# A change to a kernel

A Trainium2 kernel in raw Bass. Each change is traced through the code before it is run; then its result is given, and at the end why.

## The inputs

From the reference program:

~~~python
D_MODEL = 1024
BATCH = 1
SEQ = 512
DEPTH = 2
GRID_W = 64
CTX_LEN = 256
EPS = 1e-6
ROPE_BASE = 10000.0
Q_BLOCK = 128
NEG_INF = -1e30
A_HEADS = 4
A_NOPE = 128
A_ROPE = 64
A_V = 128
A_Q_RANK = 256
A_KV_RANK = 128
B_HEADS = 8
B_KV_HEADS = 2
B_HD = 64
WINDOW = 128
C_HEADS = 4
C_DK = 64
C_DV = 128
C_DECAY_RANK = 16
C_DECAY_TEMP = 16.0
C_CHUNK = 64
D_HEADS = 4
D_KV_HEADS = 2
D_HD = 128
N_BRANCH = 4
BRANCH_W = 512
D_FF = 4 * D_MODEL
A_COLS = A_Q_RANK + A_KV_RANK + A_ROPE
B_COLS = (B_HEADS + 2 * B_KV_HEADS) * B_HD
C_COLS = 2 * C_HEADS * C_DK + 2 * C_HEADS * C_DV + 2 * C_DECAY_RANK
D_COLS = (D_HEADS + 2 * D_KV_HEADS) * D_HD
GATE_COLS = N_BRANCH * D_MODEL
IN_SPLITS = (A_COLS, B_COLS, C_COLS, D_COLS, GATE_COLS)
IN_COLS = A_COLS + B_COLS + C_COLS + D_COLS + GATE_COLS
kernel_name = 'hybrid_parallel_mixer_flow_block'
_drawn_inputs = setup_inputs
def setup_inputs(seed: int = 0) -> dict:
    key = jax.random.key(seed)
    ks = jax.random.split(key, 24)
    f32 = jnp.float32
    L, D = DEPTH, D_MODEL
    def nrm(k, shape, scale):
        return jax.random.normal(k, shape, f32) * scale
    def gain(k, shape):
        return 1.0 + 0.05 * jax.random.normal(k, shape, f32)
    return {
        'x': nrm(ks[0], (BATCH, SEQ, D), 1.0),
        'c': nrm(ks[1], (BATCH, D), 1.0),
        'ctx': nrm(ks[2], (BATCH, CTX_LEN, D), 1.0),
        'c_ctx': nrm(ks[3], (D,), 1.0),
        'ada_w': nrm(ks[4], (L, D, 6 * D), 0.5 * D ** -0.5),
        'ada_b': nrm(ks[5], (L, 6 * D), 0.01),
        'norm1_w': gain(ks[6], (L, D)),
        'norm2_w': gain(ks[7], (L, D)),
        'w_in': nrm(ks[8], (L, D, IN_COLS), D ** -0.5),
        'mla_q_norm_w': gain(ks[9], (L, A_Q_RANK)),
        'mla_w_uq': nrm(ks[10], (L, A_Q_RANK, A_HEADS * (A_NOPE + A_ROPE)), A_Q_RANK ** -0.5),
        'mla_kv_norm_w': gain(ks[11], (L, A_KV_RANK)),
        'mla_w_ukv': nrm(ks[12], (L, A_KV_RANK, A_HEADS * (A_NOPE + A_V)), A_KV_RANK ** -0.5),
        'swa_sink': nrm(ks[13], (L, B_HEADS), 1.0),
        'gla_w_decay': nrm(ks[14], (L, 2, C_DECAY_RANK, C_HEADS * C_DK), C_DECAY_RANK ** -0.5),
        'gla_b_decay': nrm(ks[15], (L, 2, C_HEADS * C_DK), 0.01),
        'gla_norm_w': gain(ks[16], (L, C_DV)),
        'gqa_q_norm_w': gain(ks[17], (L, D_HD)),
        'gqa_k_norm_w': gain(ks[18], (L, D_HD)),
        'w_branch': nrm(ks[19], (L, N_BRANCH, BRANCH_W, D), BRANCH_W ** -0.5),
        'w_o': nrm(ks[20], (L, D, D), D ** -0.5),
        'mlp_w1': nrm(ks[21], (L, D, D_FF), D ** -0.5),
        'mlp_w2': nrm(ks[22], (L, D_FF, D), D_FF ** -0.5),
        'final_norm_w': gain(ks[23], (D,)),
    }
def setup_inputs(seed=0):
    import zlib
    import numpy as np
    out = dict(_drawn_inputs(seed))
    spreads = {}
    factors = {'norm1_w': 3.5,
     'mla_q_norm_w': 8.0,
     'mla_kv_norm_w': 8.0,
     'swa_sink': 64.0,
     'gla_b_decay': 8.0,
     'gla_norm_w': 7.152,
     'gqa_q_norm_w': 8.0,
     'gqa_k_norm_w': 8.0}
    for name, (base, spread) in spreads.items():
        noise = np.random.default_rng([zlib.crc32(name.encode()), seed]).standard_normal(out[name].shape)
        drawn = base * np.exp(spread * noise) if base else spread * noise
        out[name] = __import__('jax').numpy.asarray(drawn.astype(out[name].dtype))
    for name, factor in factors.items():
        out[name] = (out[name] * factor).astype(out[name].dtype)
    return out
~~~

## The kernel

This version passes the check below. Parts that the changes do not touch are left out, as marked.

~~~python
import numpy as np
import concourse.bass as bass
from concourse import mybir
from contextlib import ExitStack, contextmanager
P = 128
D_MODEL, SEQ, CTX, DEPTH, GRID_W = 1024, 512, 256, 2, 64
T = SEQ + CTX
KT = D_MODEL // P
NB, LB = T // P, SEQ // P
EPS, ROPE_BASE, NEG_INF = 1e-6, 10000.0, -1e30
A_HEADS, A_NOPE, A_ROPE, A_V, A_Q_RANK, A_KV_RANK = 4, 128, 64, 128, 256, 128
B_HEADS, B_KV, B_HD, WINDOW = 8, 2, 64, 128
# ... lines 13 to 15 left out
N_BRANCH, BRANCH_W, D_FF = 4, 512, 4096
# ... lines 17 to 28 left out
BRANCHES = "CABD"
# ... lines 30 to 34 left out
N_GATE = N_BRANCH * KT
MOD_SHIFT1, MOD_SCALE1, MOD_GATE1, MOD_SHIFT2, MOD_SCALE2, MOD_GATE2 = (KT * n for n in range(6))
PROJ = {
    "C": [("r", h) for h in range(4)] + [("misc", 0), ("q", 0), ("q", 1), ("k", 0), ("k", 1)] + [("v", h) for h in range(4)],
    "A": [("ckv", 0), ("cq", 0), ("cq", 1)],
    "B": [("k", 0)] + [("q", j) for j in range(4)] + [("v", 0)],
# ... lines 41 to 46 stand in the diff
               {"C": LEVEL_GATES + 5 * WHOLE_GATES[1], "A": 2, "B": 5, "D": 3})
FIRST_GATE = [{b: sum(n_gates[a] for a in BRANCHES[:n]) for n, b in enumerate(BRANCHES)} for n_gates in LATER_GATES]
COL, N_COLS = {}, 0
for _name, _n in (("ada_b", ADA_TILES), ("norm1", KT), ("norm2", KT), ("final", KT), ("a_q", 2), ("a_kv", 1),
                  ("c_norm", 1), ("d_q", 1), ("d_k", 1), ("c_bias", C_HEADS), ("sink", B_HEADS)):
    COL[_name] = N_COLS
    N_COLS += _n
class Signal:
    def __init__(self, sem, unit=1, half=False, credit=0):
        self.sem, self.unit, self.half, self.credit = sem, unit, half, credit
class Counts:
# ... lines 58 to 61 left out
    def next(self, sig, n=1):
        if self.turn is None:
            self.taken[sig] = self.taken.get(sig, 0) + n
            return self.taken[sig] * sig.unit + sig.credit
        self.body[sig] = self.body.get(sig, 0) + n
        first = (self.taken.get(sig, 0) + self.body[sig]) * sig.unit + sig.credit
        return self.turn * (self.per_turn(sig) * sig.unit) + first
# ... lines 69 to 91 left out
    def next(self, slot, sig):
        free = self.last(slot)
        self.declared[sig] = self.declared.get(sig, 0) + 1
        self.held[slot] = (sig.sem, self.declared[sig] + sig.credit)
        return free
    def job_before_last(self, counts, x, sig):
        before = self.declared.get(sig, 0) + sig.credit - 1 + x
# ... lines 99 to 103 left out
def build(nc, w_ada, w8, w_gate, w_merge, xT, cvec, cols_d, small_d, wdec_d, tabs_d, const_d, glamask_d, winmask_d, out):
# ... lines 105 to 107 left out
    with ctx:
# ... lines 109 to 117 left out
        R_X, R_H, R_M, R_Y, R_S = 0, KT, 3 * KT, 4 * KT, 5 * KT
        X = rows("X", R_X, KT)
        Hh, Hl = rows("Hh", R_H, KT, f32r), rows("Hl", R_H + KT, KT, f32r)
        Mh, Ml = rows("Mh", R_H, KT, f32r), rows("Ml", R_H + KT, KT, f32r)
        M = rows("M", R_M, KT)
# ... lines 123 to 184 left out
        slot = [ctx.enter_context(nc.psum_tensor(f"slot{k}", [P, 1024], f32)) for k in range(4)]
# ... lines 186 to 191 left out
        g_kept = nc.dram_tensor("g_kept", [N_GATE, P, T], f32, kind="Internal").ap()
        cs_kept = nc.dram_tensor("cs_kept", [2, P, KT], f32, kind="Internal").ap()
        x_kept = nc.dram_tensor("x_kept", [P, KT, T], f32, kind="Internal").ap()
        def sig(name, **kw):
            return Signal(ctx.enter_context(nc.semaphore(name)), **kw)
        raw_full = [sig(f"raw_full{k}", unit=16, half=True) for k in range(2)]
        ada_full = [sig(f"ada_full{k}", unit=16, half=True) for k in range(2)]
        ada_first_full = [sig(f"ada_first_full{c}", unit=16) for c in range(FIRST_PIECES)]
        x_first = [sig(f"x_first{k}", unit=16) for k in range(2)]
        masks_in = sig("masks_in", unit=16)
        a_high, a_low = sig("a_high"), sig("a_low")
        split_high, split_low, masks_split = sig("split_high"), sig("split_low"), sig("masks_split")
        ada_g_full = [sig(f"ada_g_full{k}", unit=16) for k in range(2)]
        ada_read, ada_summed = sig("ada_read"), sig("ada_summed")
        cs_packed, cs_saved, cs_back = sig("cs_packed"), sig("cs_saved", unit=16), sig("cs_back", unit=16)
        high_done, low_done = sig("high_done"), sig("low_done")
        job_done = sig("job_done")
        logits_copied, logits_saved = sig("logits_copied"), sig("logits_saved", unit=16)
        logits_back = [sig(f"logits_back{k}", unit=16) for k in range(2)]
        part_done, ada_g_copied, column_ready, column_read = sig("part_done"), sig("ada_g_copied"), sig("column_ready"), sig("column_read")
        gate_ready, z_read = sig("gate_ready"), sig("z_read")
# ... lines 213 to 219 stand in the diff
        mod_read, gain_ready = sig("mod_read"), sig("gain_ready")
        x_squared, part_summed = sig("x_squared"), sig("part_summed")
        squared, sum_done, ln_read, rstd_ready = sig("squared"), sig("sum_done"), sig("ln_read"), sig("rstd_ready")
        scaled, h_high, h_ready, x_updated = sig("scaled"), sig("h_high"), sig("h_ready"), sig("x_updated")
# ... lines 224 to 234 left out
        merged, m_high, m_low = sig("merged"), sig("m_high"), sig("m_low")
# ... lines 236 to 244 left out
        def col(layer, name, k=0):
            return cols[:, layer, COL[name] + k:COL[name] + k + 1]
        COPIES = {b: sum({"r": 0, "v": 2}.get(kind, 1) for kind, _ in PROJ[b]) for b in BRANCHES}
        B_SPLITS = sum(kind != "v" for kind, _ in PROJ["B"])
        COPIES["A"] += A_HEADS + A_HEADS // 2 + A_HEADS + NB
        OTHER_COPIES = sum(COPIES[b] for b in BRANCHES[1:])
# ... lines 251 to 339 left out
        for sizes, n_gates in zip(SIZES, LATER_GATES):
            for b in BRANCHES:
# ... lines 342 to 350 left out
        def _(sp):
            def tile(src, dst, full, p, size):
                sp.dma_start(dst[p][:, 0:size, :], src).then_inc(full[p].sem, 16)
            for dst, src in ((cv[:, :], cvec), (cols[:, :, :], cols_d), (ident_all[:, :], const_d)):
                sp.dma_start(dst, src).then_inc(consts_in.sem, 16)
            for k in range(2):
                half = slice(k * KT // 2, (k + 1) * KT // 2)
                sp.dma_start(X[:, half, :], xT[:, half, :]).then_inc(x_first[k].sem, 16)
            jobs = at8 = merges = kept = outs = 0
            def weights(src, size):
# ... lines 361 to 363 left out
                tile(src, raw, raw_full, jobs % 2, size)
# ... lines 365 to 370 left out
            def keep_logits(layer, end):
                nonlocal kept
                nq = queries(layer)
                while kept < end:
                    sp.wait_ge(logits_copied.sem, 2 * N_GATE + kept + 1 if layer else 2 * kept + 2)
                    sp.dma_start(g_kept[kept][:, 0:nq], logits_out[:, 0:nq]).then_inc(logits_saved.sem, 16)
                    kept += 1
            def bring_logits(layer, g, x):
# ... lines 379 to 381 left out
                sp.wait_ge(logits_saved.sem, 16 * (layer * N_GATE + g + x + 1))
                if x >= 2:
                    sp.wait_ge(gate_ready.sem, merges - 1)
                sp.dma_start(logits_in[x % 2][:, 0:nq], g_kept[g + x][:, 0:nq]).then_inc(logits_back[x % 2].sem, 16)
            for c in range(FIRST_PIECES):
# ... lines 387 to 389 left out
                for a in range(2):
                    src = w_ada[a * KT + 2 * c:a * KT + 2 * c + 2].rearrange("t p k n -> p t k n")
                    sp.dma_start(ada_first[c][:, 2 * a:2 * a + 2, :, :], src).then_inc(ada_first_full[c].sem, 16)
            for layer in range(DEPTH):
                gate_jobs, kept = [], 0
                for b in BRANCHES:
# ... lines 396 to 401 left out
                    for j in range(LATER_GATES[layer][b]):
                        keep_logits(layer, sum(j <= jobs - 4 for j in gate_jobs))
                        gate_jobs.append(jobs)
                        weights(w_gate[layer * N_GATE + len(gate_jobs) - 1], KT)
                        if j > 0:
                            ada_tile(layer, len(gate_jobs) - 2)
                    first = BRANCHES.index(b) * KT
                    for x in range(KT + 1):
                        keep_logits(layer, sum(j <= jobs - 4 for j in gate_jobs))
                        if x < KT:
                            weights(w_merge[layer * N_GATE + first + x], BK)
# ... lines 413 to 421 left out
            for k in range(KT):
                sp.wait_ge(out_ready.sem, k + 1)
                sp.dma_start(out[:, k, :], M[:, k, 0:SEQ]).then_inc(out_saved.sem, 16)
            sp.wait_ge(out_saved.sem, 16 * KT)
        @block.gpsimd
        def _(pool):
# ... lines 428 to 440 left out
            for layer in range(DEPTH):
                nq = queries(layer)
                if layer == 0:
                    for dst, src in ((glamask[:, :, :], glamask_d), (winmask[:, :, :], winmask_d)):
                        pool.dma_start(dst, src).then_inc(masks_in.sem, 16)
                else:
                    pool.wait_ge(ff_read.sem, w.next(ff_read, 2 * FF_GROUPS * KT))
                    pool.dma_start(x_kept, X[:, :, :]).then_inc(x_saved.sem, 16)
                    pool.wait_ge(x_saved.sem, w.next(x_saved))
                tables("C", layer)
                for b, after in zip(BRANCHES, BRANCHES[1:] + "M"):
                    if b == "C":
                        pool.wait_ge(copied.sem, w.next(copied, COPIES["C"] + (OTHER_COPIES if layer else 0)))
                        for h in range(C_HEADS):
                            for n, m in enumerate(LEVELS):
                                if n >= 2:
                                    pool.wait_ge(lvl_done.sem, w.next(lvl_done, 2 if n == 3 else 1))
                                elif h > 0:
# ... lines 459 to 465 left out
                    if after != "M":
# ... lines 467 to 469 left out
                            for side in range(2):
                                pool.dma_start(cs_kept[side], cs[:, side * KT:(side + 1) * KT]).then_inc(cs_saved.sem, 16)
                    else:
                        if layer == 0:
# ... lines 474 to 482 stand in the diff
            w, slots = Counts(pe), Slots(init_done)
            jobs = [0]
            parts_done = [0]
            def mm(dst, lhsT, rhs, start=True, stop=True):
# ... lines 487 to 505 left out
            def first_modulation(c):
# ... lines 507 to 509 left out
                for k in range(KT):
                    strip = slice(32 * (k % 4), 32 * (k % 4 + 1))
# ... lines 512 to 539 left out
            def modulation_in(dst, full, tile):
                pe.wait_ge(full.sem, w.next(full))
                for k in range(KT):
                    strip = slice(32 * (k % 4), 32 * (k % 4 + 1))
                    last = mm(dst[strip, :], cs_wide[:, k, :], tile[:, k, :], start=k < 4, stop=k >= 4)
                last.then_inc(ada_read.sem, 1)
            def ones_sum(where, src, n, release, first=True, last=True):
                if first:
                    pe.wait_ge(*slots.next(where, release))
                for lo, hi in chunks(n):
                    ins = mm(slot[where][:, lo:hi], ones[:, :], src[:, lo:hi], start=first, stop=last)
# ... lines 551 to 621 left out
            def last_column():
                mm(later_cols, mod_g_t[(N_GATE - 1) % 2][:, :], sel).then_inc(column_ready.sem, 1)
# ... lines 624 to 628 left out
            def transposes(where, dst, src, blocks, release):
                pe.wait_ge(*slots.next(where, release))
                for n in range(blocks):
                    last = pe.transpose(dst[:, n * P:(n + 1) * P], src[:, n * P:(n + 1) * P], ident[:, :])
                return last
            def rotate(where, src):
                pe.wait_ge(*slots.next(where, rot_read))
                mm(slot[where][:, 0:SEQ], rot_t, src[:, 0:SEQ]).then_inc(rot_done.sem, 1)
            def chain_rotate(bank, src, parts=P):
                pe.wait_ge(*slots.next(("rotated", bank), rot_read))
                mm(ROTATED_A[bank][0:parts, :], rot_t[0:parts, 0:parts], src[0:parts, 0:SEQ]).then_inc(rot_done.sem, 1)
# ... lines 640 to 644 left out
            def project(branch, nq):
                plan = PROJ[branch]
                for n in range(len(plan) + 1):
                    if n < len(plan):
# ... lines 649 to 654 left out
                        elif branch != "C" or n != 1:
# ... lines 656 to 667 left out
                    elif branch == "B":
                        pe.wait_ge(copied.sem, slots.declared[copied] - 1)
                        rotate(beside, rotated(branch, kind, j))
                    elif branch == "D":
                        pe.wait_ge(squared.sem, w.next(squared))
                        ones_sum(beside, SQ["D"][(n - 1) % 2], nq if kind == "q" else T, ln_read).then_inc(sum_done.sem, 1)
                    elif branch == "A":
# ... lines 675 to 682 left out
            def branch_c(layer, nq):
# ... lines 684 to 687 left out
                def output(h):
# ... lines 689 to 691 left out
                    for c in range(nc_q):
                        s = slice(c * P, (c + 1) * P)
# ... lines 694 to 701 left out
                for h in range(C_HEADS):
# ... lines 703 to 708 left out
                    for n in range(len(LEVELS) + 1):
# ... lines 710 to 724 left out
                        for c in range(LB):
                            s = slice(c * P, (c + 1) * P)
                            last = mm(level_at[where][:, s], left[:, s], right[:, s])
                        if nq == T:
# ... lines 729 to 731 left out
                            for c in range(LB, NB):
                                s, d = slice(c * P, (c + 1) * P), slice((c - LB) * P, (c - LB + 1) * P)
# ... lines 734 to 738 left out
                        if n == 0:
                            pe.wait_ge(*slots.next("c1", state_ready))
                            pe.wait_ge(kt_copied.sem, w.next(kt_copied))
                            for c in range(NB):
                                s = slice(c * P, (c + 1) * P)
# ... lines 744 to 788 left out
            def attention(branch, layer):
# ... lines 790 to 794 left out
                for i in range(len(tiles) + LAG + 1):
                    if i < len(tiles):
# ... lines 797 to 801 left out
                        qs_ = slice(n * P, (n + 1) * P)
                        if branch == "B":
# ... lines 804 to 807 left out
                            if near:
                                keys = slice(near[0] * P, (near[-1] + 1) * P)
# ... lines 810 to 851 left out
                    if LAG <= i < len(tiles) + LAG:
# ... lines 853 to 855 left out
                        for lo, hi in key_units(tile):
                            pe.wait_ge(*slots.next(("unit", units % 2), pt_ready))
# ... lines 858 to 877 left out
            def mlp(nq):
                def hidden(x, loop):
                    if loop == "first" and x == 0:
                        two_jobs(Hh, Hl, nq, ff_read, h_ready)
                    elif loop != "first" or x > 1:
# ... lines 883 to 900 left out
            for layer in range(DEPTH):
# ... lines 902 to 909 left out
                for b in BRANCHES:
# ... lines 911 to 926 left out
                for k in range(KT):
                    job(Mh, Ml, nq, x_updated, per_k=m_low if k == 0 else None)
# ... lines 929 to 931 left out
        def _(act):
# ... lines 933 to 938 left out
            def high(n, p):
                act.wait_ge(raw_full[p].sem, w.next(raw_full[p]))
                size = SIZES[jobs[0] // N_JOBS][n]
                act.activation(wh[p][:, 0:size, :], raw[p][:, 0:size, :], ACT.Copy).then_inc(high_done.sem, 1)
            def square(k, n):
                if k == 2 or k >= 4:
                    act.wait_ge(part_summed.sem, w.next(part_summed))
                act.activation(tmp[:, k % 2, 0:n], X[:, k, 0:n], ACT.Square).then_inc(x_squared.sem, 1)
# ... lines 947 to 956 left out
            def rsqrt(src, n, dim, rstd, sums_to_take=1):
                act.wait_ge(sum_done.sem, w.next(sum_done, sums_to_take))
                act.activation(rstd[:, 0:n], src[:, 0:n], ACT.Ln, scale=1.0 / dim, bias=epsc[:, 0:1]).then_inc(ln_read.sem, 1)
# ... lines 960 to 964 left out
            def later_out(layer, part):
# ... lines 966 to 972 left out
                dst, src = (logits_out[:, 0:SEQ], later[:, 0:SEQ]) if part == 0 else (logits_out[:, SEQ:T], later[:, 0:CTX])
                act.activation(dst, src, ACT.Copy).then_inc(logits_copied.sem, 1)
# ... lines 975 to 978 left out
            def later_ada_out(bank):
                g = kept[0]
                act.activation(mod_g_t[g % 2][:, :], bank[:, CTX:CTX + P], ACT.Copy).then_inc(ada_g_copied.sem, 1)
                if g > 0:
                    act.activation(mod[:, ADA_FIRST + g - 1, :], bank[:, CTX + P:CTX + P + 2], ACT.Copy).then_inc(column_read.sem, 1)
            def whole_out(layer, i, more):
# ... lines 985 to 988 left out
                act.activation(logits_out[:, 0:SEQ], level_at[i], ACT.Copy).then_inc(logits_copied.sem, 1)
                if layer == 0:
                    act.activation(logits_out[:, SEQ:T], beside[:, 0:CTX], ACT.Copy).then_inc(logits_copied.sem, 1)
# ... lines 992 to 998 left out
            def norm(n, gain, shift_at, first=False):
# ... lines 1000 to 1006 left out
                for k in range(KT):
# ... lines 1008 to 1016 left out
                    act.activation(Hh[:, k, 0:n], tmp[:, k % 2, 0:n], ACT.Copy).then_inc(h_high.sem, 1)
# ... lines 1018 to 1022 left out
            def project(branch, layer, nq):
                plan = PROJ[branch]
                def copy_out(n, kind, j, s):
# ... lines 1026 to 1028 left out
                    elif kind == "misc":
                        act.activation(misc, s[:, 0:T], ACT.Copy).then_inc(copied.sem, 1)
                    elif branch == "C" and kind in "qk":
                        dst, scale = (qq, C_DK ** -0.5) if kind == "q" else (kk, 1.0)
                        for half in range(2):
                            for copy in range(2):
                                ins = act.activation(dst[copy * C_DK:(copy + 1) * C_DK, 2 * j + half, 0:nn],
                                                     s[half * C_DK:(half + 1) * C_DK, 0:nn], ACT.Copy, scale=scale)
                        ins.then_inc(copied.sem, 1)
                    elif kind == "v":
                        act.activation(VT[branch][j % 2], s[:, 0:T], ACT.Copy).then_inc(copied.sem, 1)
                    elif branch == "A":
                        act.activation(SQ["A"][n % 2][:, 0:nn], s[:, 0:nn], ACT.Square).then_inc(squared.sem, 1)
                        act.activation(XS[:, j if kind == "cq" else 2, 0:nn], s[:, 0:nn], ACT.Copy).then_inc(copied.sem, 1)
                    elif branch == "B":
                        if n >= 3:
                            act.wait_ge(split_low.sem, w.next(split_low))
                        act.activation(rotated("B", kind, j)[:, 0:nn], s[:, 0:nn], ACT.Copy).then_inc(copied.sem, 1)
                    else:
                        act.activation(SQ["D"][n % 2][:, 0:nn], s[:, 0:nn], ACT.Square).then_inc(squared.sem, 1)
                        act.activation(QY[:, j, 0:nn] if kind == "q" else KD[:, j, 0:nn], s[:, 0:nn], ACT.Copy).then_inc(copied.sem, 1)
                def split_into_high(kind, j):
                    act.wait_ge(roped.sem, w.next(roped))
                    src = rotated("B", kind, j)
                    for g in range(B_KV):
                        part = slice(g * B_HD, (g + 1) * B_HD)
                        if kind == "q":
                            ins = act.activation(QS[part, 2 * j + g, 0:nq], src[part, 0:nq], ACT.Copy)
                        else:
                            for copy in range(2):
                                ins = act.activation(K_HIGH[g][copy * B_HD:(copy + 1) * B_HD, 0:T], src[part, 0:T], ACT.Copy)
# ... lines 1060 to 1062 left out
                for n in range(len(plan) + 1):
# ... lines 1064 to 1076 left out
                    if kind == "v":
                        act.wait_ge(tr_done.sem, w.next(tr_done))
                        dst = VB[:, :, :].rearrange("p a t -> p (a t)") if branch == "B" else V[:, j, :]
                        act.activation(dst, slot[beside][:, 0:T], ACT.Copy).then_inc(copied.sem, 1)
                    elif branch == "A" and kind == "ckv":
                        rsqrt(slot[3], T, A_KV_RANK, RSTD["A"][1], 1)
                    elif branch == "D":
# ... lines 1084 to 1086 left out
                if branch == "B":
                    if layer == 0:
                        act.wait_ge(masks_in.sem, w.next(masks_in, 2))
                    act.activation(ident_r[:, :], ident, ACT.Copy)
                    act.activation(winmask_r[:, :, :], winmask[:, :, :], ACT.Copy).then_inc(masks_split.sem, 1)
# ... lines 1092 to 1096 left out
            def branch_c(layer, nq):
                f, b = slice(0, C_DK), slice(C_DK, P)
# ... lines 1099 to 1109 left out
                def output_high(h):
                    act.wait_ge(y_full.sem, w.next(y_full))
                    act.activation(Yh[:, h, 0:nq], QY[:, h, 0:nq], ACT.Copy).then_inc(y_high.sem, 1)
# ... lines 1113 to 1115 left out
                for h in range(C_HEADS):
# ... lines 1117 to 1127 left out
                    for n, m in enumerate(LEVELS):
# ... lines 1129 to 1139 left out
                        if n == 0:
# ... lines 1141 to 1144 left out
                            act.activation(kit, slot[0][:, 0:T], ACT.Copy).then_inc(kt_copied.sem, 1)
                            for i in range(1, WHOLE_GATES[layer]):
                                whole_out(layer, i, True)
                        if n == 1:
                            act.wait_ge(lvl_done.sem, w.next(lvl_done))
                            ins = act.activation(acc[:, 0:SEQ], level_at[0], ACT.Copy)
                            if nq == T:
                                ins = act.activation(acc[:, SEQ:T], level_ctx_at[0], ACT.Copy)
# ... lines 1153 to 1164 left out
            def branch_a(layer, nq):
                for h in range(A_HEADS):
                    act.wait_ge(proj_done.sem, w.next(proj_done))
                    act.activation(KN[h], slot[2 * (h % 2)][:, 0:T], ACT.Copy).then_inc(copied.sem, 1)
                va = VA[:, :, :].rearrange("p a t -> p (a t)")
                for n in range(NB):
                    act.wait_ge(proj_done.sem, w.next(proj_done))
                    act.activation(va[:, n * SEQ:(n + 1) * SEQ], slot[2 * (n % 2)][:, 0:SEQ], ACT.Copy).then_inc(copied.sem, 1)
                act.wait_ge(normed.sem, w.next(normed, 3))
                for j in range(2):
                    act.wait_ge(proj_done.sem, w.next(proj_done))
                    act.activation(QR[:, j, 0:nq], slot[2 * j][:, 0:nq], ACT.Copy).then_inc(copied.sem, 1)
                for h in range(A_HEADS):
                    act.wait_ge(proj_done.sem, w.next(proj_done))
                    act.activation(QY[:, h, 0:nq], slot[2 * (h % 2)][:, 0:nq], ACT.Copy).then_inc(copied.sem, 1)
                    if h == 0:
                        act.wait_ge(roped.sem, w.next(roped, 2 + (6 if layer else 0)))
                        act.activation(KR_HIGH, KR, ACT.Copy).then_inc(a_high.sem, 1)
                    elif h < 3:
                        j = h - 1
                        act.wait_ge(roped.sem, w.next(roped))
                        for odd in range(2):
                            part = slice(odd * A_ROPE, (odd + 1) * A_ROPE)
                            ins = act.activation(Yh[part, 2 * j + odd, 0:nq], QR[part, j, 0:nq], ACT.Copy)
                        ins.then_inc(a_high.sem, 1)
            def attention(branch, layer):
# ... lines 1191 to 1194 left out
                for i in range(len(tiles) + LAG + 2):
                    if i - 1 > LAG and tiles[i - LAG - 2]["last"]:
                        act.wait_ge(o_done.sem, w.next(o_done))
                        for hi_, ps in output_parts(branch, tiles[i - LAG - 2], Yh):
                            ins = act.activation(hi_, ps, ACT.Copy)
                        ins.then_inc(y_high.sem, 1)
                    if LAG < i <= len(tiles) + LAG:
                        tile = tiles[i - LAG - 1]
                        for lo, hi in key_units(tile):
                            act.wait_ge(prob_t.sem, w.next(prob_t))
                            act.activation(PT[branch][:, lo:hi, tile["col"]:tile["col"] + P],
                                           unit_bank(units)[:, 0:(hi - lo) * P].rearrange("p (b s) -> p b s", s=P), ACT.Copy).then_inc(pt_ready.sem, 1)
# ... lines 1207 to 1222 left out
            def merge(branch, nq):
                act.preload_act_table(ACT.Sigmoid)
                for x in range(KT):
                    n = jobs[0] % N_JOBS
                    p = n % 2
                    high(n + 1, 1 - p)
                    act.wait_ge(logits_back[x % 2].sem, w.next(logits_back[x % 2]))
# ... lines 1230 to 1241 stand in the diff
                    row = ada_prod[t % 2][:, side, :]
                    ins = act.activation(row, row, ACT.Copy, accum_out=mod_some[:, t, side:side + 1])
                ins.then_inc(ada_summed.sem, 1)
            def mlp(nq, ada):
                def group(n, loop):
                    first, final = loop == "first", loop == "last"
                    def hidden_high(p, j):
                        act.wait_ge(ff_read.sem, w.next(ff_read))
                        act.activation(Uh[:, j, 0:nq], tmp[:, 2 + p, 0:nq], ACT.Copy).then_inc(u_high.sem, 1)
# ... lines 1251 to 1269 left out
                def high_at(m):
                    act.wait_ge(raw_full[m % 2].sem, w.next(raw_full[m % 2]))
                    act.activation(wh[m % 2][:, 0:KT, :], raw[m % 2][:, 0:KT, :], ACT.Copy).then_inc(high_done.sem, 1)
# ... lines 1273 to 1284 left out
            for layer in range(DEPTH):
# ... lines 1286 to 1295 left out
                if layer:
                    act.wait_ge(x_saved.sem, w.next(x_saved))
                for b in BRANCHES:
                    project(b, layer, nq)
                    if b == "C":
                        branch_c(layer, nq)
                    if b == "A":
                        branch_a(layer, nq)
# ... lines 1304 to 1311 stand in the diff
                square(KT - 1, nq)
                norm(nq, gain2, MOD_SHIFT2)
                mlp(nq, layer < DEPTH - 1)
            norm(SEQ, None, 0)
        @block.vector
        def _(dve):
# ... lines 1318 to 1322 left out
            def low(n, p=None):
# ... lines 1324 to 1326 left out
                dve.tensor_tensor(wl[p][:, 0:size, :], raw[p][:, 0:size, :], wh[p][:, 0:size, :].bitcast(f32),
                                  ALU.subtract).then_inc(low_done.sem, 1)
# ... lines 1329 to 1339 left out
            def last_column():
                dve.wait_ge(column_ready.sem, w.next(column_ready))
                dve.tensor_copy(mod[:, ADA_FIRST + N_GATE - 1, :], later_cols).then_inc(column_read.sem, 1)
                dve.wait_ge(column_read.sem, w.next(column_read, N_GATE))
# ... lines 1344 to 1358 left out
            def low_part(k, n):
                dve.wait_ge(h_high.sem, w.next(h_high))
                dve.tensor_tensor(Hl[:, k, 0:n], tmp[:, k % 2, 0:n], Hh[:, k, 0:n].bitcast(f32), ALU.subtract).then_inc(h_ready.sem, 1)
                dve.wait_ge(h_ready.sem, w.next(h_ready))
            def norm(n, gain, layer):
                dve.wait_ge(rstd_ready.sem, w.next(rstd_ready))
                rstd = tmp[:, 2, 0:n]
                if gain is None:
                    for k in range(KT):
                        dve.scalar_tensor_tensor(out=M[:, k, 0:n], in0=X[:, k, 0:n], scalar=col(layer, "final", k), in1=rstd,
                                                 op0=ALU.mult, op1=ALU.mult).then_inc(out_ready.sem, 1)
                    return
                for k in range(KT):
                    if k >= 2:
                        low_part(k - 2, n)
                    dve.tensor_tensor(tmp[:, k % 2, 0:n], X[:, k, 0:n], rstd, ALU.mult).then_inc(scaled.sem, 1)
# ... lines 1375 to 1378 left out
            def first_norm(layer):
                def piece_in(c):
                    dve.wait_ge(ada_read.sem, w.next(ada_read, 4))
                    src = slot[2 + c // 2][:, (c % 2) * SEQ:(c % 2 + 1) * SEQ]
                    dve.tensor_copy(mod_t[:, c * SEQ:(c + 1) * SEQ], src).then_inc(mod_t_ready.sem, 1)
                def piece_columns(c):
                    two = slice(2 * c, 2 * c + 2)
# ... lines 1386 to 1395 left out
                def scale(k):
                    if k >= 2:
                        low_part(k - 2, T)
                    dve.tensor_tensor(tmp[:, k % 2, 0:T], X[:, k, 0:T], tmp[:, 2, 0:T], ALU.mult).then_inc(scaled.sem, 1)
# ... lines 1400 to 1416 left out
            def rope(row, rotated_at, t, parts=P, src=None):
                src = row if src is None else src
                dve.wait_ge(rot_done.sem, w.next(rot_done))
                r = slice(0, parts)
                dve.tensor_tensor(t[r, 0:SEQ], rotated_at[r, 0:SEQ], sin_t[r, :], ALU.mult).then_inc(rot_read.sem, 1)
                done(dve.tensor_tensor(row[r, 0:SEQ], src[r, 0:SEQ], cos_t[r, :], ALU.mult))
                dve.wait_ge(rot_read.sem, w.next(rot_read))
                dve.tensor_tensor(row[r, 0:SEQ], row[r, 0:SEQ], t[r, 0:SEQ], ALU.add).then_inc(roped.sem, 1)
            def decay_sums(layer, h):
                f, b = slice(0, C_DK), slice(C_DK, P)
# ... lines 1427 to 1429 left out
                done(dve.tensor_tensor(la, la, diff[0], ALU.subtract))
# ... lines 1431 to 1440 left out
                dve.tensor_tensor(diff[0].rearrange("p (b s) -> p b s", s=P), totb, cumy.rearrange("p (b s) -> p b s", s=P),
                                  ALU.subtract).then_inc(diff_ready.sem, 1)
# ... lines 1443 to 1466 left out
            def split_into_low(nq, kind, j):
                dve.wait_ge(split_high.sem, w.next(split_high))
                src = rotated("B", kind, j)
                for g in range(B_KV):
                    part, other = slice(g * B_HD, (g + 1) * B_HD), slice((1 - g) * B_HD, (2 - g) * B_HD)
                    if kind == "q":
                        high = QS[part, 2 * j + g, 0:nq].bitcast(f32)
                        ins = dve.tensor_tensor(QS[other, 2 * j + g, 0:nq], src[part, 0:nq], high, ALU.subtract)
                    else:
                        high = K_HIGH[g][part, 0:T].bitcast(f32)
                        for copy in range(2):
                            ins = dve.tensor_tensor(K_LOW[g][copy * B_HD:(copy + 1) * B_HD, 0:T], src[part, 0:T], high, ALU.subtract)
                ins.then_inc(split_low.sem, 1)
            def branch_c(layer, nq):
                f, b = slice(0, C_DK), slice(C_DK, P)
# ... lines 1482 to 1504 left out
                def output_low(h):
                    dve.wait_ge(y_full.sem, w.next(y_full))
                    dve.wait_ge(y_high.sem, w.next(y_high))
                    dve.tensor_tensor(Yl[:, h, 0:nq], QY[:, h, 0:nq], Yh[:, h, 0:nq].bitcast(f32), ALU.subtract).then_inc(y_low.sem, 1)
                for h in range(C_HEADS):
                    def difference(n):
# ... lines 1511 to 1513 left out
                        dve.tensor_tensor(diff[level_buffer(n)][:, 0:nq].rearrange("p (b s) -> p b s", s=2 * m),
                                          cumy[:, 0:nq].rearrange("p (b s) -> p b s", s=2 * m), mid, ALU.subtract).then_inc(diff_ready.sem, 1)
# ... lines 1516 to 1541 left out
                    def state_step(step):
                        for part, order in orders:
                            src, dst = order[step], order[step + 1]
                            if step == 0:
                                ins = dve.tensor_copy(state[part, dst, :], ds[part, src, :])
                            else:
                                ins = dve.scalar_tensor_tensor(out=state[part, dst, :], in0=state[part, src, :], scalar=dec[part, src:src + 1],
                                                               in1=ds[part, src, :], op0=ALU.mult, op1=ALU.add)
                        return ins
                    for n, m in enumerate(LEVELS):
# ... lines 1552 to 1579 left out
                        elif n == NB:
# ... lines 1581 to 1597 left out
            def branch_a(layer, nq):
# ... lines 1599 to 1605 left out
                rope(KR, ROTATED_A[0], ROT["A"], A_ROPE, src=misc)
# ... lines 1607 to 1610 left out
                for j in range(2):
                    rope(QR[:, j, :], ROTATED_A[1 - j], ROT["A"])
                    dve.wait_ge(roped.sem, w.next(roped))
                    if j == 0:
                        dve.wait_ge(a_high.sem, w.next(a_high))
                        dve.tensor_tensor(KR_LOW, KR, KR_HIGH.bitcast(f32), ALU.subtract).then_inc(a_low.sem, 1)
                for j in range(2):
                    dve.wait_ge(a_high.sem, w.next(a_high))
                    for odd in range(2):
                        part, other = slice(odd * A_ROPE, (odd + 1) * A_ROPE), slice((1 - odd) * A_ROPE, (2 - odd) * A_ROPE)
                        high = Yh[part, 2 * j + odd, 0:nq].bitcast(f32)
                        ins = dve.tensor_tensor(Yh[other, 2 * j + odd, 0:nq], QR[part, j, 0:nq], high, ALU.subtract)
                    ins.then_inc(a_low.sem, 1)
            def attention(branch, layer):
# ... lines 1625 to 1627 left out
                for i in range(len(tiles) + LAG + 2):
# ... lines 1629 to 1631 left out
                    if i < len(tiles):
# ... lines 1633 to 1636 left out
                        done(dve.reduce_max(rowmax[:, s:s + 1], slot[i % 2][:, a:b], axis=AX.X))
# ... lines 1638 to 1655 left out
                    if i - 1 > LAG and tiles[i - LAG - 2]["last"]:
                        dve.wait_ge(y_high.sem, w.next(y_high))
                        for (lo_, ps), (hi_, _) in zip(output_parts(branch, tiles[i - LAG - 2], Yl), output_parts(branch, tiles[i - LAG - 2], Yh)):
                            ins = dve.tensor_tensor(lo_, ps, hi_.bitcast(f32), ALU.subtract)
# ... lines 1660 to 1674 left out
            def merge(branch, layer, nq):
                for x in range(KT):
                    n = jobs[0] % N_JOBS
                    p = n % 2
# ... lines 1679 to 1684 stand in the diff
                    if branch == BRANCHES[0]:
                        dve.tensor_tensor(m, g, z, ALU.mult).then_inc(z_read.sem, 1)
                    else:
                        t = tmp[:, 2 + p, 0:nq]
                        dve.tensor_tensor(t, g, z, ALU.mult).then_inc(z_read.sem, 1)
                        dve.wait_ge(z_read.sem, w.next(z_read))
                        dve.tensor_tensor(m, m, t, ALU.add).then_inc(merged.sem, 1)
                        dve.wait_ge(merged.sem, w.next(merged))
# ... lines 1693 to 1698 stand in the diff
                    first, final = loop == "first", loop == "last"
                    n_ada = len(ADA_STEPS[loop])
                    def hidden_low(p, j):
                        dve.wait_ge(u_high.sem, w.next(u_high))
                        dve.tensor_tensor(Ul[:, j, 0:nq], tmp[:, 2 + p, 0:nq], Uh[:, j, 0:nq].bitcast(f32), ALU.subtract).then_inc(u_low.sem, 1)
                        dve.wait_ge(u_low.sem, w.next(u_low))
                    for x in range(2 * KT):
                        p = (n + x) % 2
                        if not (first and x == 0) and not (final and x == 2 * KT - 1):
                            dve.wait_ge(high_done.sem, w.next(high_done))
                            q = 1 - p
                            dve.tensor_tensor(wl[q][:, 0:KT, :], raw[q][:, 0:KT, :], wh[q][:, 0:KT, :].bitcast(f32), ALU.subtract).then_inc(low_done.sem, 1)
# ... lines 1711 to 1723 left out
                    if ada:
# ... lines 1725 to 1727 left out
                        elif final:
# ... lines 1729 to 1743 left out
            def add_to_x(k, where, gate_at, n):
                for lo, hi, side in sides(n):
                    ins = dve.scalar_tensor_tensor(out=X[:, k, lo:hi], in0=slot[where][:, lo:hi], scalar=mod[:, gate_at + k, side:side + 1],
                                                   in1=X[:, k, lo:hi], op0=ALU.mult, op1=ALU.add)
# ... lines 1748 to 1759 left out
            for layer in range(DEPTH):
# ... lines 1761 to 1777 left out
                for b in BRANCHES:
# ... lines 1779 to 1784 left out
                        dve.wait_ge(tab_in.sem, w.next(tab_in))
                    if b == "A":
                        branch_a(layer, nq)
                    if b != "C":
# ... lines 1789 to 1799 stand in the diff
                dve.wait_ge(x_updated.sem, w.next(x_updated, KT))
                add_squares(KT - 1, nq)
                norm(nq, gain2, layer)
                mlp(nq, layer < DEPTH - 1)
            norm(SEQ, None, DEPTH - 1)
# ... lines 1805 to 1822 left out
def kernel(x, c, ctx, c_ctx, ada_w, ada_b, norm1_w, norm2_w, w_in, mla_q_norm_w, mla_w_uq, mla_kv_norm_w, mla_w_ukv,
# ... lines 1824 to 1835 left out
    for l in range(DEPTH):
# ... lines 1837 to 1855 left out
        for b in BRANCHES:
# ... lines 1857 to 1859 left out
        per = lambda a: a.reshape(-1, P).T
        decay_bias = np.stack([np.concatenate([gla_b_decay[l, d, h * C_DK:(h + 1) * C_DK] for d in range(2)]) for h in range(C_HEADS)], 1)
        cols.append(np.concatenate([per(ada_b[l]), per(norm1_w[l]), per(norm2_w[l]), per(final_norm_w), per(mla_q_norm_w[l]),
                                    per(mla_kv_norm_w[l]), per(gla_norm_w[l]), per(gqa_q_norm_w[l]), per(gqa_k_norm_w[l]),
# ... lines 1864 to 1877 left out
    arrays = {
        "ada": np.concatenate(ada),
        "w8": np.concatenate(w8), "w_gate": np.concatenate(w_gate), "w_merge": np.concatenate(w_merge),
        "xT": feature_major(np.concatenate([x[0], ctx[0]], axis=0)),
# ... lines 1882 to 1893 left out
~~~

## The check

Each version is built for the chip and then run in the instruction-level simulator with its race detector on. The run must end, and the outputs must be finite and agree with the reference within bounds. A version can fail by a data race, a semaphore race, a deadlock, NaN or inf, wrong values, a read of memory that it has not written, or a refusal by the build. The simulator fills memory that was never written with NaN and refuses most reads of bytes that still belong to an earlier tile.

## Change 1, to the kernel above

~~~diff
--- before.py
+++ after.py
@@ -41,6 +41,7 @@
     "D": [("q", j) for j in range(4)] + [("k", 0), ("k", 1), ("v", 0), ("v", 1)],
 }
 FIRST_PIECES = KT // 2
+X_PIECES = 4
 N_PROJ = {b: len(PROJ[b]) for b in BRANCHES}
 LEVEL_GATES, WHOLE_GATES = 12, (1, 2)
 LATER_GATES = ({"C": LEVEL_GATES + 5 * WHOLE_GATES[0], "A": 3, "B": 8, "D": 4},
@@ -213,7 +214,8 @@
         ff_read = sig("ff_read", credit=2)
         act_own, dve_own = sig("act_own"), sig("dve_own")
         consts_in, tab_in, small_in = sig("consts_in", unit=16), sig("tab_in", unit=16), sig("small_in", unit=16)
-        x_in, x_saved, out_saved = sig("x_in", unit=16), sig("x_saved", unit=16), sig("out_saved", unit=16)
+        x_in = [sig(f"x_in{c}", unit=16) for c in range(X_PIECES)]
+        x_saved, out_saved = sig("x_saved", unit=16), sig("out_saved", unit=16)
         init_done, cs_ready, silu_e = sig("init_done"), sig("cs_ready"), sig("silu_e")
         nsink_ready = sig("nsink_ready")
         mod_t_ready, mod_done = sig("mod_t_ready"), sig("mod_done")
@@ -474,9 +476,13 @@
                             pool.wait_ge(cs_saved.sem, w.next(cs_saved, 2))
                             rows_in = cs_kept.rearrange("s p k -> s (p k)").unsqueeze(0).to_broadcast([P, 2, D_MODEL])
                             pool.dma_start(cs_rows[:, :, :], rows_in).then_inc(cs_back.sem, 16)
-                        pool.dma_start(X[:, :, :], xT if layer == 0 else x_kept).then_inc(x_in.sem, 16)
+                        per = KT // X_PIECES
+                        for c in range(X_PIECES):
+                            pool.wait_ge(gate_ready.sem, w.next(gate_ready, N_GATE - KT + per if c == 0 else per))
+                            piece = slice(c * per, (c + 1) * per)
+                            src = xT if layer == 0 else x_kept
+                            pool.dma_start(X[:, piece, 0:nq], src[:, piece, 0:nq]).then_inc(x_in[c].sem, 16)
                 if layer < DEPTH - 1:
-                    pool.wait_ge(gate_ready.sem, w.next(gate_ready, N_GATE))
                     modulation_tiles((layer + 1) * ADA_TILES)
         @block.tensor
         def _(pe):
@@ -1230,12 +1236,19 @@
                     if x >= 2:
                         act.wait_ge(z_read.sem, w.next(z_read))
                     act.activation(tmp[:, p, 0:nq], logits_in[x % 2][:, 0:nq], ACT.Sigmoid).then_inc(gate_ready.sem, 1)
+                    if branch == BRANCHES[-1] and x > 0:
+                        merged_high(x - 1, nq)
                     act.wait_ge(job_done.sem, w.next(job_done))
                     jobs[0] += 1
                 act.preload_act_table_set(EXP_AND_LN)
                 act.wait_ge(z_read.sem, w.next(z_read, 2))
-                if branch != BRANCHES[0]:
+                if branch == BRANCHES[-1]:
+                    merged_high(KT - 1, nq)
+                elif branch != BRANCHES[0]:
                     act.wait_ge(merged.sem, w.next(merged, KT))
+            def merged_high(k, nq):
+                act.wait_ge(merged.sem, w.next(merged))
+                act.activation(Mh[:, k, 0:nq], M[:, k, 0:nq], ACT.Copy).then_inc(m_high.sem, 1)
             def ada_sum(t, loop):
                 act.wait_ge(ada_read.sem, w.next(ada_read))
                 for side in range(ada_sides(loop)):
@@ -1304,8 +1317,6 @@
                     if b != "C":
                         attention(b, layer)
                     merge(b, nq)
-                for k in range(KT):
-                    act.activation(Mh[:, k, 0:nq], M[:, k, 0:nq], ACT.Copy).then_inc(m_high.sem, 1)
                 for k in range(KT):
                     begin_job((k - 1, nq) if k else None)
                 act.wait_ge(x_updated.sem, w.next(x_updated))
@@ -1679,6 +1690,8 @@
                     low(n + 1)
                     if layer == 0 and branch == BRANCHES[-1] and x == 0:
                         last_column()
+                    if branch == BRANCHES[-1] and x >= 2:
+                        merged_low(x - 2, nq)
                     dve.wait_ge(gate_ready.sem, w.next(gate_ready))
                     dve.wait_ge(job_done.sem, w.next(job_done))
                     g, z, m = tmp[:, p, 0:nq], slot[2 * p][:, 0:nq], M[:, x, 0:nq]
@@ -1693,6 +1706,12 @@
                     jobs[0] += 1
                 if branch == BRANCHES[0]:
                     dve.wait_ge(z_read.sem, w.next(z_read, KT))
+                if branch == BRANCHES[-1]:
+                    for k in range(KT - 2, KT):
+                        merged_low(k, nq)
+            def merged_low(k, nq):
+                dve.wait_ge(m_high.sem, w.next(m_high))
+                dve.tensor_tensor(Ml[:, k, 0:nq], M[:, k, 0:nq], Mh[:, k, 0:nq].bitcast(f32), ALU.subtract).then_inc(m_low.sem, 1)
             def mlp(nq, ada):
                 n = jobs[0] % N_JOBS
                 def group(first_tile, loop):
@@ -1789,11 +1808,9 @@
                         attention(b, layer)
                     merge(b, layer, nq)
                 for k in range(KT):
-                    dve.wait_ge(m_high.sem, w.next(m_high))
-                    dve.tensor_tensor(Ml[:, k, 0:nq], M[:, k, 0:nq], Mh[:, k, 0:nq].bitcast(f32), ALU.subtract).then_inc(m_low.sem, 1)
-                dve.wait_ge(x_in.sem, w.next(x_in))
-                for k in range(KT):
                     p = begin_job((k - 1, nq) if k else None)
+                    if k % (KT // X_PIECES) == 0:
+                        dve.wait_ge(x_in[k * X_PIECES // KT].sem, w.next(x_in[k * X_PIECES // KT]))
                     if k == 0:
                         modulation_ready(layer, ADA_FIRST, ADA_TILES, gain2, "norm2", MOD_SCALE2)
                     add_to_x(k, 2 * p, MOD_GATE1, nq).then_inc(x_updated.sem, 1)
~~~

### Trace

1. The hunks, in order.
   - `X_PIECES = 4` is a new constant.
   - `x_in` becomes four semaphores. `x_saved` and `out_saved` stay as they were.
   - Pool: the single X load becomes four loads of two rows each, width `0:nq`, each after a `gate_ready` wait. The old wait for `N_GATE` before `modulation_tiles` goes.
   - ACT `merge`: for the last branch D, `merged_high(x - 1)` runs inside the loop and `merged_high(KT - 1)` after it. It reads M, writes Mh, waits `merged` and increments `m_high`.
   - ACT layer loop: the eight Mh copies go.
   - DVE `merge`: `merged_low(x - 2)` runs inside the loop, with k = 6 and 7 after it. It reads M and Mh, writes Ml, waits `m_high` and increments `m_low`.
   - DVE layer loop: the Ml loop and the single `x_in` wait go. Waits on `x_in[0..3]` enter the w_o loop.

2. Pool counts. `per = 8 // 4 = 2` and `N_GATE = 32`. In layer 0 the waits are 32 - 8 + 2 = 26, then 28, 30, 32. Each branch merge gives eight `gate_ready` increments, 32 a layer. So 26 is the sigmoid x = 1 of D, and 32 is x = 7 of D. In layer 1 the same calls give 58, 60, 62, 64, and ACT reaches 64 there. The old code took 32 in layer 0 only, which leaves the same base of 32 for layer 1. The removed wait stood for value 32, and the fourth piece now waits for 32 before `modulation_tiles`. Nothing is lost.

3. Can the Pool waits close a cycle? ACT's sigmoid in D needs `logits_back` (an SP load), `raw_full` (SP) and `z_read` (DVE). DVE first needs `x_in` in the w_o loop, after `merge` has returned. No printed line of the D merge waits for something that Pool issues after the new waits. The cs_rows load is queued before them, as it was. No cycle.

4. X pieces. Slices 0:2, 2:4, 4:6 and 6:8 cover all eight rows. DVE waits at k = 0, 2, 4, 6, with indices `k * 4 // 8` = 0, 1, 2, 3. Each semaphore gets one DMA per layer: 16, then 32, and the wait asks for 16, then 32. Each transfer has its own semaphore, so the partial counts of two transfers in flight cannot mix. That is the hazard the Trainium skill's DMA page describes for a shared semaphore, and here it does not arise. `add_to_x(k)` reads X row k after its piece. At k = 1, row 1 is in piece 0. ACT's `square` and the later readers come behind `x_updated`.

5. Width. Layer 0 has nq = T, so the load is whole. In layer 1 only 0:512 returns. Does anything later read columns 512:768 of X? The printed readers in layer 1 after this point are `add_to_x(k, ..., nq)`, ACT's `begin_job((k - 1, nq))`, `square(KT - 1, nq)`, `norm(nq, ...)`, `mlp(nq, ...)` and `norm(SEQ, ...)`. The full save to `x_kept` happens at the start of layer 1, from X after layer 0, where the load was full. The context columns are not needed again.

6. What do the X rows hold when the load lands? Any branch data there had to be dead before the old load, which was issued without the `gate_ready` wait. The new load sits at the same place in Pool's order behind additional waits, and no wait in front of it is removed. It can only start later. The `x_saved` wait still comes before it in layer 1.

7. Mh and Ml share rows `R_H` and `R_H + KT` with Hh and Hl. Does PE still read Hh while D merges? The gate jobs read H. Later gates total 12 + 5 + 3 + 8 + 4 = 32 in layer 0 and 12 + 10 + 2 + 5 + 3 = 32 in layer 1. SP streams D's gate weights in the loop over `LATER_GATES[layer][b]`, before the `w_merge` loop of the same branch. So all H jobs come before D's merge jobs in the weight order. Mh row 0 is written after `merged` for x = 0, which DVE raises after `job_done` of merge job 0. The Trainium skill's tensor engine page says that MATMULs start and complete in program order, so every earlier read of H is over. Ml row 0 is written by DVE at x = 2, also after that `job_done`.

8. Do merge jobs 1 to 7 read anything under Mh? They read the Y high and low parts. Those declarations are left out. The printed code writes Yh in branches C and A, before B's and D's projections, which still need H. A Yh or Yl inside the H rows would have destroyed H for them. So Mh and Ml are disjoint from Y.

9. ACT and DVE by hand, in D.
   - x = 0: ACT does `high(n + 1)`, the sigmoid, then waits `job_done`. DVE does `low`, waits gate and job, adds into M row 0 and raises `merged`.
   - x = 1: ACT does `high`, the sigmoid, then `merged_high(0)`. This needs DVE's trip 0, which needs the first gate and job 0, both available. It raises `m_high` for row 0. DVE's trip 1 needs gate 1, raised before `merged_high(0)`.
   - x = 2: DVE does `low(n + 1)`, then `merged_low(0)`, which needs `m_high` for row 0 from ACT's trip 1. ACT's trip 2 waits `z_read` of trip 0, then does the sigmoid, then `merged_high(1)`, which needs DVE's trip 1.
   - x = 7: ACT's `merged_high(6)` needs DVE's trip 6, whose `merged_low(4)` needs `m_high` for row 4 from ACT's trip 5. DVE's trip 7 does `merged_low(5)`, from ACT's trip 6.
   - After the loop: ACT does `merged_high(7)`, DVE does `merged_low(6)` and `merged_low(7)`. Rows 0 to 7 are each done once.
   Each wait points to a strictly earlier item, so there is no deadlock. The tables match too: the Trainium skill's ScalarE page says copy is in every set, so Copy beside Sigmoid is sound.

10. Counts. ACT takes `merged` eight times in D, the same total as the old `w.next(merged, KT)`. The k-th wait equals the k-th increment, and DVE is the only one to raise it. `m_high` and `m_low` stay at eight per layer with one producer each. PE's first w_o job takes `per_k=m_low`. An `m_low` increment follows DVE's `m_high` wait, so it also covers Mh.

11. Same-engine dependence. `merged_low` reads M rows whose add DVE has already waited for with `dve.wait_ge(merged.sem, ...)`, row 7 included. DVE writes M row x while ACT reads row x - 1, which are different rows. The operands of both new instructions are full-width SBUF tensors and keep the shapes and dtypes of the removed lines. No PSUM is touched.

12. Removed blocks. The old ACT copies relied on `merged` for KT, now replaced by per-row waits. The old DVE `x_in` wait preceded all of `begin_job`. Now it follows `begin_job(None)` at k = 0 and `begin_job((k - 1, nq))` later, where any work on X concerns row k - 1, whose piece was waited at or before k - 1. At k = 2 that is row 1, piece 0. Closed.

13. Names and space. `merged_high` and `merged_low` are defined in the engine functions before the layer loop calls them. Three more semaphores are added. The full list is partly left out, but the printed ones stay below the 256 on the core, of which some are reserved. SBUF does not grow.

14. Weighing. No fault is found. The riskiest new access is the Mh write over the Hh rows during D's merge. It is closed by `act.wait_ge(merged.sem, w.next(merged))`, behind DVE's `job_done` wait and PE's in-order completion. What remains is an unseen alias or an unseen use of `gate_ready` on Pool. The forecast is that the version passes.

Verdict before the run: it passes the check (chance of passing: 90 in 100).

### Result

The version passed the check. It also gave the right result on a Trainium2 chip.

## Why change 1 passed

A near version failed with a semaphore race:

~~~text
SemaphoreRace: DVE (I-22636) waits for semaphore $142 x_in >= 16, which can be met by Pool (I-1323) (incremented it to 16) and also by Pool (I-1329) (incremented it to 64): on hardware the wait may pass after either.
~~~

From that version to this one:

~~~diff
--- before.py
+++ after.py
@@ -215,5 +215,6 @@
         act_own, dve_own = sig("act_own"), sig("dve_own")
         consts_in, tab_in, small_in = sig("consts_in", unit=16), sig("tab_in", unit=16), sig("small_in", unit=16)
-        x_in, x_saved, out_saved = sig("x_in", unit=16), sig("x_saved", unit=16), sig("out_saved", unit=16)
+        x_in = [sig(f"x_in{c}", unit=16) for c in range(X_PIECES)]
+        x_saved, out_saved = sig("x_saved", unit=16), sig("out_saved", unit=16)
         init_done, cs_ready, silu_e = sig("init_done"), sig("cs_ready"), sig("silu_e")
         nsink_ready = sig("nsink_ready")
@@ -481,5 +482,5 @@
                             piece = slice(c * per, (c + 1) * per)
                             src = xT if layer == 0 else x_kept
-                            pool.dma_start(X[:, piece, 0:nq], src[:, piece, 0:nq]).then_inc(x_in.sem, 16)
+                            pool.dma_start(X[:, piece, 0:nq], src[:, piece, 0:nq]).then_inc(x_in[c].sem, 16)
                 if layer < DEPTH - 1:
                     modulation_tiles((layer + 1) * ADA_TILES)
@@ -1810,5 +1811,5 @@
                     p = begin_job((k - 1, nq) if k else None)
                     if k % (KT // X_PIECES) == 0:
-                        dve.wait_ge(x_in.sem, w.next(x_in))
+                        dve.wait_ge(x_in[k * X_PIECES // KT].sem, w.next(x_in[k * X_PIECES // KT]))
                     if k == 0:
                         modulation_ready(layer, ADA_FIRST, ADA_TILES, gain2, "norm2", MOD_SCALE2)
~~~

The new version splits one load of X into four Pool DMAs, and DVE starts `add_to_x` on row 0 after only the first piece. The easiest break is the completion count. Pool waits on `gate_ready` (26, 28, 30, 32 in layer 0), which orders only the issue of each piece; no printed wait makes one piece finish before the next is issued. The kernel keeps this right with `x_in = [sig(f"x_in{c}", unit=16) for c in range(X_PIECES)]`, `.then_inc(x_in[c].sem, 16)` and the wait on `x_in[k * X_PIECES // KT]`. Each semaphore receives one DMA per layer, so 16 or 32 can only mean that piece has landed.

The near version sent all four increments to one `x_in`. Its message says DVE's wait for 16 can be met by I-1323 (to 16) and also by I-1329 (to 64). The deciding rule is in the message, and the DMA skill page gives the mechanism: up to 16 engines finish independently, and two DMAs in flight on one semaphore can fill each other's count. DVE could then read rows 0 and 1 of X before they land; no chip run of that version is shown, so stale values there are inferred.

The Mh and Ml writes over Hh and Hl are the other risk. DVE's `job_done` wait, ACT's `merged` wait and PE's in-order completion cover them.

The trace in hindsight. The forecast was right. Step 4 decided it: one semaphore per piece, one DMA on each per layer, which is the very point on which the near version fails. Steps 7 and 9 close the other real risk, the Mh and Ml writes during D's merge. Step 8 rested on the left-out declarations of the Y rows and inferred that they are disjoint from Mh and Ml; step 6 inferred from the old load's place in Pool's order that the X rows were free; step 3 spoke for the printed lines only. The pass settles these three for the simulator, and the right result on the chip agrees.

To carry over. When one DMA is split into pieces that the consumer awaits one at a time, check that each piece that can be in flight with another has its own semaphore; a wait on the issuing queue between pieces that does not depend on the earlier piece's completion orders their issue and not their completion.
